# One streaming step: S5 and mLSTM mixer, then top-4 expert layer

A Trainium2 kernel in raw Bass, and a series of changes to it. Each change is traced through the code, then its result is given.

The kernel takes 320 rows in tiles of 128, 128 and 64 rows, normalises them, and projects them through 28 weight groups that the sync engine streams into three slots of `wr`. TensorE computes the S5, mLSTM, GLU and output projections into PSUM banks, counting them in `pj_done`; ScalarE and VectorE empty the banks and return them through `pj_free0` and `pj_free1`. VectorE then adds the output projections to the residual rows in `acc`, writes the normalised rows `xm`, and selects four of 32 experts per row. A register loop over experts and blocks of 64 rows gathers rows by matmul, runs the expert weights from `ring`, and adds the results back into `acc`, which is normalised and stored. Counting semaphores order the engines, and the `do` wrappers make an engine wait for its own previous instruction.

## The inputs

The reference program's inputs, by name, type and shape:

~~~text
x_prompt: float32 [1, 256, 1024]
x_sample: float32 [1, 64, 1024]
state_s5_re: float32 [1, 1, 32, 64]
state_s5_im: float32 [1, 1, 32, 64]
state_ml_C: float32 [1, 1, 4, 128, 128]
state_ml_n: float32 [1, 1, 4, 128]
state_ml_m: float32 [1, 1, 4]
norm_mix: float32 [1, 1024]
w_in: float32 [1, 1024, 4616]
b_ig: float32 [1, 4]
b_fg: float32 [1, 4]
s5_a_re: float32 [1, 32, 64]
s5_a_im: float32 [1, 32, 64]
s5_log_dt: float32 [1, 32]
s5_b_re: float32 [1, 32, 64, 16]
s5_b_im: float32 [1, 32, 64, 16]
s5_c_re: float32 [1, 32, 16, 64]
s5_c_im: float32 [1, 32, 16, 64]
s5_d: float32 [1, 512]
w_s5_glu: float32 [1, 512, 2048]
ml_gn: float32 [1, 512]
w_ml_out: float32 [1, 512, 1024]
w_out: float32 [1, 1024, 1024]
norm_moe: float32 [1, 1024]
w_router: float32 [1, 1024, 32]
b_router: float32 [1, 32]
w_gate_up: float32 [1, 32, 1024, 2048]
b_gate_up: float32 [1, 32, 2048]
w_down: float32 [1, 32, 1024, 1024]
b_down: float32 [1, 32, 1024]
norm_final: float32 [1024]
~~~

## The kernel

This version passes the check below. Parts that the changes do not touch are left out, as marked.

~~~python
from contextlib import ExitStack
import numpy as np
import concourse.bass as bass
from concourse import mybir
P = 128
ALU = mybir.AluOpType
ACT = mybir.ActivationFunctionType
AX_X = mybir.AxisListType.X
F32 = mybir.dt.float32
BF16 = mybir.dt.bfloat16
I32 = mybir.dt.int32
U32 = mybir.dt.uint32
D = 1024
DK = D // P
TP, TS = 256, 64
T = TP + TS
TILES = [(0, 128), (128, 128), (256, 64)]
CH = 64
NC = T // CH
NCP = TP // CH
DS5, S5G, S5C, S5P = 512, 32, 16, 64
NJ = S5G * S5P // P
H, HD = 4, 128
NE, TOPK, FF = 32, 4, 1024
FK = FF // P
SLOT = 64
MAXB = -(-T // SLOT)
EPS = 1e-6
LIMIT, ALPHA = 7.0, 1.702
D_IN = DS5 + 4 * H * HD + 2 * H + 2 * D
GATE0 = DS5 + 4 * H * HD
TWO_PI = 6.283185307179586
# ... lines 33 to 35 left out
PI_IN = 3.1415925
ROUND = 1.5 * 2 ** 23
C_ID, C_TRI, C_ONE, C_SLOT, C_EXP = 0, 128, 256, 384, 512
C_KEEP = 544
C_CAUSAL, C_PAR, C_HEAD, C_SEG = 544, 608, 610, 1122
C_ALL = C_SEG + T
CHUNK = 2048
GU_CHUNKS, DN_CHUNKS = DK, FK // 2
CHUNKS = GU_CHUNKS + DN_CHUNKS
# ... lines 45 to 60 left out
def hybrid_stream_step(nc, a, out):
    with ExitStack() as ctx:
        def sb(name, shape, dt=F32):
            return ctx.enter_context(nc.sbuf_tensor(name, shape, dt))
        sems = {}
        def S(name):
            if name not in sems:
                sems[name] = ctx.enter_context(nc.semaphore(name))
            return sems[name]
        class Order:
            def __init__(self, eng, name):
                self.eng, self.sem, self.count = eng, S(name), 0
            def start(self, ins):
                self.count += 1
                ins.then_inc(self.sem, 1)
            def wait(self):
                self.eng.wait_ge(self.sem, self.count)
            def __call__(self, ins):
                self.start(ins)
                self.wait()
# ... lines 81 to 87 left out
        bg = sb("bg", [P, NE, 2, FK])
        cst = sb("cst", [P, C_KEEP])
        vc = sb("vc", [P, 16])
        st = sb("st", [P, 24])
        tab = sb("tab", [P, NE, 6])
        sm = sb("sm", [P, 640])
        rm = sb("rm", [H, T])
        cum = sb("cum", [1, NE + 1], I32)
        cumf = sb("cumf", [1, 4, NE + 1])
        psum = ctx.enter_context(nc.psum_tensor("psum", [P, 8, 512], F32))
        PJ = [psum[:, 0], psum[:, 1], psum[:, 4], psum[:, 5]]
        GU, DN, XB, PTB, CB = 0, 2, 4, 5, 6
        XT = (2, 6, 4)
        ident = cst[:, C_ID:C_ID + P]
        ones = cst[:, C_ONE:C_ONE + P]
        def flat(t):
            n = len(t.shape)
            if n == 2:
                return t[:, :]
            names = " ".join("abcde"[:n - 1])
            return t.rearrange(f"p {names} -> p ({names})")
        def cut(ap, *dims):
            names = "abcde"[:len(dims)]
            return ap.rearrange(f"p ({' '.join(names)}) -> p {' '.join(names)}", **dict(zip(names, dims)))
        class Space:
            def __init__(self, buf, start=0, end=None):
                self.buf, self.at, self.end = buf, start, end or buf.shape[1]
            def take(self, *dims):
                n = int(np.prod(dims))
                self.at += n
                assert self.at <= self.end
                return cut(self.buf[:, self.at - n:self.at], *dims) if len(dims) > 1 else self.buf[:, self.at - n:self.at]
# ... lines 120 to 124 left out
        WORK = r.at
# ... lines 126 to 129 left out
        WORK_END = r.at
# ... lines 131 to 159 left out
        WT_AT = w.at
# ... lines 161 to 167 left out
        hb = w.take(FK, 2, SLOT)
        osb = w.take(2 * 512)
        xeT, sg, hT = w.take(DK, SLOT), w.take(FK, SLOT), w.take(FK, SLOT)
        pb = cut(w.take(96).bitcast(BF16), 3, SLOT)
        pw = w.take(3, P)
        pt = w.take(T)
        cur = w.take(6)
        w = Space(m2, 3 * CHUNK)
        parts = cut(w.take(3 * 3 * D // 2).bitcast(BF16), 3, 3, D)
        nmb = w.take(D)
        rest = cut(m2[:, CHUNK:CHUNK + 3 * D], 3, D)
        square2 = cut(m2[:, 0:3 * D], 3, D)
        nfb = flat(uT[:, :, :])[:, 0:D]
        bdn = flat(oT[:, :, :])[0:3 * NE, 0:D]
        w = Space(flat(gates[:, :, :, :]))
        xm = w.take(3, D)
        bd3 = cut(w.take(D // 2).bitcast(BF16), 1, D)[0:3 * NE, 0]
        sel = cut(w.take(NE * SLOT // 2).bitcast(BF16), NE, SLOT)[0:3 * NE]
        wrt = w.take(DK, NE)
        brt = w.take(NE)
        w = Space(sm)
        pcol = w.take(7, NJ)
        M_FR, M_FI, M_MAG, M_COS, M_SIN, M_H0R, M_H0I = range(7)
        fin = w.take(4, NJ)
        wcol = w.take(3, NC, H)[0:CH]
        dec = w.take(H, NC)
        bns, mv = w.take(H, 6), w.take(H, 2)
        den = w.take(2 * H)
        bcol = w.take(2)
        top = [(w.take(NE), w.take(8), w.take(8).bitcast(U32), w.take(16)) for _ in TILES]
# ... lines 198 to 203 left out
        def by_chunk(k):
            return cut(rows[k], NC, CH)
# ... lines 206 to 226 left out
        G_IN, G_GLU, G_ML, G_OUT = 0, 18, 22, 24
        T_GLU, T_ML, T_OUT = 36, 52, 60
        def bank(j):
            return PJ[j % 2] if j < T_GLU else PJ[j % 4]
        S5_AT, ML_AT = 9, 27
# ... lines 232 to 253 left out
        def expert_chunk(eng, c, e):
            dst = ring[:, c * CHUNK:(c + 1) * CHUNK]
            if c < GU_CHUNKS:
                src = a["w_gate_up"][0, bass.ds(e, 1), c * P:(c + 1) * P, :].rearrange("a p n -> p (a n)")
            else:
                k = 2 * (c - GU_CHUNKS)
                src = a["w_down"][0, bass.ds(e, 1), k * P:(k + 2) * P, :].rearrange("a (k p) n -> p (a k) n", p=P)
                dst = cut(dst, 2, D)
            eng.dma_start(dst, src).then_inc(S(f"w_landed{c}"), 16)
        @block.sync
        def _(sp):
            for i, (t0, n) in enumerate(TILES):
                sp.dma_start(acc[0:n, i, :], x_rows[i]).then_inc(S(f"x_landed{i}"), 16)
            sp.dma_start(cst[:, :], a["consts"][:, 0:C_KEEP]).then_inc(S("cst_landed"), 16)
            for g, dmas in enumerate(groups):
                if g >= 3:
                    sp.wait_ge(S("group_used"), g - 2)
                for kk, c0, src in dmas:
                    dst = cut(wr[:, g % 3], kk, CHUNK // kk)[:, :, c0:c0 + src.shape[2]]
                    sp.dma_start(dst, src).then_inc(S(f"slot_landed{g % 3}"), 16)
                if g == 23:
                    sp.wait_ge(S("hT_read"), NC)
                    sp.wait_ge(S("cn_ready"), NC)
                    sp.wait_ge(S("co_read"), 4)
                    for i, (t0, n) in enumerate(TILES):
                        sp.dma_start(acc[0:n, i, :], x_rows[i]).then_inc(S("res_landed"), 16)
                    sp.dma_start(nmb, a["norm_moe"][0:1, :].to_broadcast([P, D])).then_inc(S("res_landed"), 16)
                if g == 25:
                    sp.wait_ge(S("pj_done"), T_OUT)
                    for q in range(3):
                        sp.dma_start(bdn[q * NE:(q + 1) * NE, :], a["b_down"][0]).then_inc(S("bdn_landed"), 16)
                if g >= 24:
                    sp.wait_ge(S("states_stored"), 160)
                    for c in range((g - 24) * 3, (g - 23) * 3):
                        expert_chunk(sp, c, 0)
                if g == 26:
                    sp.wait_ge(S("mix_ready"), 8)
                    sp.dma_start(wrt, a["w_router"][0].rearrange("(k p) e -> p k e", p=P)).then_inc(S("wrt_landed"), 16)
                    sp.dma_start(brt, a["b_router"][0:1, :].to_broadcast([P, NE])).then_inc(S("wrt_landed"), 16)
            sp.wait_ge(S("pj_done"), 72)
            sp.dma_start(nfb, a["norm_final"].rearrange("(a d) -> a d", a=1).to_broadcast([P, D])).then_inc(S("nfb_landed"), 16)
            sp.wait_ge(S("cum_ready"), 1)
            with sp.Fori(1, NE) as e:
                before = sp.value_load(cum[0:1, bass.ds(e, 1)], min_val=1, max_val=NE * MAXB)
                for c in range(CHUNKS):
                    sp.wait_ge(S("chunks_used"), before * CHUNKS + (c + 1))
                    expert_chunk(sp, c, e)
            for i, (t0, n) in enumerate(TILES):
                sp.wait_ge(S("y_ready"), i + 1)
                sp.dma_start(y_rows[i], acc[0:n, i, :]).then_inc(S("y_stored"), 16)
            sp.wait_ge(S("y_stored"), 48)
        @block.tensor
        def _(pe):
            def turn(dst, src, n):
                return pe.transpose(dst, src, ident[0:n, 0:n])
            def head(h, n):
                c = C_HEAD - C_KEEP + h * P
                return cst2[0:H, c:c + n]
            def last_read(j):
                return j // 2 if j < T_GLU + 2 else j // 2 - 1
            def project(j, g, kk, rhs, col):
                pe.wait_ge(S(f"slot_landed{g % 3}"), landed[g])
                if j >= 2:
                    pe.wait_ge(S(f"pj_free{j % 2}"), last_read(j))
                w = cut(wr[:, g % 3], kk, CHUNK // kk)
                for k in range(kk):
                    mm = pe.matmul(bank(j)[:, 0:T], w[:, k, col:col + P], rhs[:, k, :], start=(k == 0), stop=(k == kk - 1))
                mm.then_inc(S("pj_done"), 1)
            def group_used(j):
                pe.wait_ge(S("pj_done"), j + 1)
                pe.sem_inc(S("group_used"), 1)
            def s5_columns(_):
                pe.wait_ge(S("prm_ready"), 1)
                for n, k in enumerate((FR, FI, MAG, COS, SIN, H0R, H0I)):
                    mm = turn(psum[:, 2, n * NJ:(n + 1) * NJ], prm[:, k, :], NJ)
                mm.then_inc(S("prmT"), 1)
            def gate_rows(_):
                pe.wait_ge(S("wg_landed"), 32)
                for k in range(DK):
                    mm = pe.matmul(psum[0:36, 5, 0:T], wg[:, k, :], xnT[:, k, :], start=(k == 0), stop=(k == DK - 1))
                mm.then_inc(S("gate_mm"), 1)
            def biases(_):
                pe.wait_ge(S("btmp_landed"), 16)
                for q in range(4):
                    mm = turn(psum[:, 3, q * P:(q + 1) * P], btmp[:, q, :], P)
                mm.then_inc(S("bgT"), 1)
            def state_in(_):
                pe.wait_ge(S("c0_landed"), 32)
                for h in range(H):
                    turn(psum[:, 6, h * P:(h + 1) * P], c0n[:, h, :], P)
                turn(psum[:, 7, 0:H], n0n, H).then_inc(S("c0T"), 1)
            def c_matrix(_):
                pe.wait_ge(S("cpad_ready"), 1)
                pe.wait_ge(S("cn0_ready"), 1)
                for k in range(2):
                    for q in range(4):
                        mm = turn(psum[:, 6 + k, q * P:(q + 1) * P], flat(cpad[:, k, q]), P)
                mm.then_inc(S("cT"), 1)
            def b_matrix(_):
                pe.wait_ge(S("bpad_ready"), 1)
                pe.wait_ge(S("ctt_ready"), 1)
                for k in range(2):
                    for q in range(4):
                        mm = turn(psum[:, 6 + k, q * P:(q + 1) * P], flat(bpad[:, k, 4 * q:4 * q + 4]), P)
                mm.then_inc(S("bT"), 1)
# ... lines 359 to 380 left out
            def s5_in(j):
                if j == 0:
                    pe.wait_ge(S("cols_ready"), 1)
                    pe.wait_ge(S("u_ready"), 1)
                else:
                    pe.wait_ge(S("bu_read"), j)
                for k in range(2):
                    mm = pe.matmul(psum[:, 2 + k, 0:T], btz[:, k, j, :], uT[:, j // 4, :], start=True, stop=True)
                mm.then_inc(S("bu_done"), 1)
# ... lines 390 to 418 left out
            def two(b, h, n):
                return psum[0:n, b + h // 2, (h % 2) * (HD + 1):(h % 2 + 1) * (HD + 1)]
# ... lines 421 to 443 left out
            def turn_chunk(c):
                pe.wait_ge(S("hn_ready"), c + 1)
                for h in range(H):
                    mm = turn(psum[:, 2, h * CH:(h + 1) * CH], hn[:, h, :], CH)
                mm.then_inc(S("hT_done"), 1)
            def states_out(s):
                pe.wait_ge(S("cn_ready"), NC)
                if s == 1:
                    pe.wait_ge(S("co_read"), 2)
                for h in range(H):
                    turn(psum[:, 6, h * P:(h + 1) * P], cn[:, s, h, 0:HD], P)
                turn(psum[0:H, 7, 0:P], cn[:, s, :, HD], P).then_inc(S("co_done"), 1)
            def s5_out_states(_):
                pe.wait_ge(S("fin_ready"), 2 * NJ)
                pe.wait_ge(S("hT_read"), NC)
                for n in range(4):
                    mm = turn(psum[0:NJ, 2, n * P:(n + 1) * P], fin[:, n, :], P)
                mm.then_inc(S("finT"), 1)
# ... lines 462 to 466 left out
            pe.wait_ge(S("vecs_landed"), 48)
            turn(psum[:, 0, 0:16], vecs, 16).then_inc(S("vcT"), 1)
            for i, (t0, n) in enumerate(TILES):
                pe.wait_ge(S("xn_ready"), i + 1)
# ... lines 471 to 496 left out
            for i in range(8):
                j = T_ML + i
                project(j, G_ML + i // 4, 4, oT, (i % 4) * P)
                if i % 4 == 3:
                    group_used(j)
            pe.wait_ge(S("mix_ready"), 8)
            j = T_OUT
            for g in range(G_OUT, G_OUT + 4):
                pe.wait_ge(S(f"slot_landed{g % 3}"), landed[g])
                for i, (t0, n) in enumerate(TILES):
                    pe.wait_ge(S(f"pj_free{j % 2}"), last_read(j))
                    for k in range(DK):
                        mm = pe.matmul(bank(j)[0:n, 0:256], gS[:, k, t0:t0 + n], cut(wr[:, g % 3], DK, 256)[:, k, :],
                                       start=(k == 0), stop=(k == DK - 1))
                    mm.then_inc(S("pj_done"), 1)
                    j += 1
                group_used(j - 1)
            for i, (t0, n) in enumerate(TILES):
                pe.wait_ge(S("xm_ready"), i + 1)
                for k in range(DK):
                    mm = turn(psum[:, XT[i] + k // 4, (k % 4) * P:(k % 4) * P + n], xm[0:n, i, k * P:(k + 1) * P], n)
                mm.then_inc(S("xmT"), 1)
            pe.wait_ge(S("wrt_landed"), 32)
            for i, (t0, n) in enumerate(TILES):
                pe.wait_ge(S("xmT_ready"), i + 1)
                for k in range(DK):
                    mm = pe.matmul(psum[0:n, i, 0:NE], xnT[:, k, t0:t0 + n], wrt[:, k, :],
                                   start=(k == 0), stop=(k == DK - 1))
                mm.then_inc(S("logits"), 1)
            pe.wait_ge(S("mask_ready"), 3)
            for i, (t0, n) in enumerate(TILES):
                for b in range(i + 1):
                    nb = TILES[b][1]
                    before = cst[0:nb, C_TRI:C_TRI + n] if b == i else ones[0:nb, 0:n]
                    pe.matmul(psum[0:n, 4, i * NE:(i + 1) * NE], before, msk[0:nb, b, :], start=(b == 0), stop=(b == i))
            for b in range(3):
                nb = TILES[b][1]
                mm = pe.matmul(psum[0:1, 3, 0:NE], ones[0:nb, 0:1], msk[0:nb, b, :], start=(b == 0), stop=(b == 2))
            mm.then_inc(S("ranks"), 1)
            def gather(g):
                pe.wait_ge(S("p_ready"), g + 1)
                for k in range(DK):
                    for i in range(3):
                        for q in range(3):
                            mm = pe.matmul(psum[:, XB, k * SLOT:(k + 1) * SLOT], parts[:, q, i, k * P:(k + 1) * P], pb[:, i, :],
                                           start=(i == 0 and q == 0), stop=(i == 2 and q == 2))
                mm.then_inc(S("gathered"), 1)
            def combine(g):
                pe.wait_ge(S("osb_ready"), 2 * g + 2)
                pe.wait_ge(S("pt_ready"), g + 1)
                for i, (t0, n) in enumerate(TILES):
                    for hf in range(2):
                        pe.wait_ge(S("added"), 6 * g + 2 * i + hf + 1)
                        pe.matmul(psum[0:n, CB + hf, :], pt[:, t0:t0 + n], osb[:, hf * 512:(hf + 1) * 512],
                                  start=True, stop=True).then_inc(S("combined"), 1)
# ... lines 552 to 596 left out
        def _(act):
            do = Order(act, "act_order")
            def by_tile(x):
                return x.rearrange("(j g) s -> j (g s)", g=2)
# ... lines 601 to 609 left out
            for i, (t0, n) in enumerate(TILES):
                act.wait_ge(S(f"x_landed{i}"), 16)
                nc.scalar.activation(xn[0:n, i, :], acc[0:n, i, :], ACT.Square, accum_out=st[0:n, i:i + 1]).then_inc(S("ss"), 1)
            for i, (t0, n) in enumerate(TILES):
                act.wait_ge(S("ms"), i + 1)
# ... lines 615 to 633 left out
            def evac(j, dst, func=ACT.Copy, scale=1.0):
                act.wait_ge(S("pj_done"), j + 1)
                nc.scalar.activation(dst, bank(j)[:, 0:T], func, scale=scale).then_inc(S(f"pj_free{j % 2}"), 1)
            def publish(j, name):
                act.wait_ge(S("pj_free0"), j // 2 + 1)
                act.wait_ge(S("pj_free1"), (j + 1) // 2)
                act.sem_inc(S(name), 1)
# ... lines 641 to 649 left out
            def biases(_):
                act.wait_ge(S("bgT"), 1)
                nc.scalar.copy(flat(bg[:, :, :, :]), psum[:, 3, :]).then_inc(S("bg_ready"), 1)
            def state_in(_):
                act.wait_ge(S("c0T"), 1)
                do(nc.scalar.copy(cn0[:, :, 0:HD], cut(psum[:, 6, :], H, HD)))
                nc.scalar.copy(cn0[:, :, HD], psum[:, 7, 0:H]).then_inc(S("cn0_ready"), 1)
            def c_matrix(_):
                act.wait_ge(S("cT"), 1)
                do(nc.scalar.copy(flat(ctt[:, 0]), psum[:, 6, :]))
                nc.scalar.mul(flat(ctt[:, 1]), psum[:, 7, :], -1.0).then_inc(S("ctt_ready"), 1)
            def b_matrix(_):
                act.wait_ge(S("bT"), 1)
                act.wait_ge(S("btz_zero"), 1)
                for k in range(2):
                    for q in range(4):
                        s = slice(32 * q, 32 * q + 32)
                        do(nc.scalar.copy(btz[s, k, q:NJ:4, :], cut(psum[s, 6 + k, :], 4, P)))
                act.sem_inc(S("btz_ready"), 1)
            def row_columns(_):
                act.wait_ge(S("wexp"), 1)
                do(nc.scalar.activation(rows[R_WI], rows[R_WI], ACT.Exp))
                nc.scalar.activation(rows[R_WE], rows[R_WE], ACT.Exp).then_inc(S("rows_ready"), 1)
                act.wait_ge(S("cols_mm"), 1)
                do(nc.scalar.copy(wcol[:, 0:2], cut(psum[0:CH, 2, 0:2 * NC * H], 2, NC, H)))
                do(nc.scalar.activation(wcol[:, 2], cut(psum[0:CH, 2, 2 * NC * H:3 * NC * H], NC, H), ACT.Exp, scale=-1.0))
                nc.scalar.copy(flat(dec), psum[:, 3, 0:H * NC]).then_inc(S("cols_ready"), 1)
            def decay_matrix(h):
                act.wait_ge(S("dm_read"), h + 1)
                nc.scalar.activation(wt[:, h], wt[:, h], ACT.Exp).then_inc(S("wt_ready"), 1)
            def natural(c):
                for i in (2 * c, 2 * c + 1):
                    act.wait_ge(S("nat_done"), i + 1)
                    if i == 1:
                        act.wait_ge(S("vn_ones"), 1)
                    dst = kn[:, c] if i % 2 == 0 else vn[:, c, :, 0:HD]
                    nc.scalar.copy(dst, cut(psum[0:CH, 6 + i % 2, :], H, HD)).then_inc(S("nat_read"), 1)
            def chunk(c):
                act.wait_ge(S("var_ready"), c + 1)
                nc.scalar.activation(den[0:CH, H:2 * H], den[0:CH, 0:H], ACT.Sqrt).then_inc(S("std_ready"), 1)
            def states_out(s):
                act.wait_ge(S("co_done"), s + 1)
                nc.scalar.copy(flat(stage[s][0]), psum[:, 6, :]).then_inc(S("co_read"), 1)
                nc.scalar.copy(stage[s][1], psum[0:H, 7, 0:P]).then_inc(S("co_read"), 1)
                act.wait_ge(S("co_read"), 2 * s + 2)
                o = 4 + 5 * s
# ... lines 696 to 699 left out
            def s5_out_states(_):
                act.wait_ge(S("finT"), 1)
                do(nc.scalar.copy(stage5, cut(psum[0:NJ, 2, :], 4, P)))
                for n, o in enumerate((2, 3, 7, 8)):
                    act.dma_start(by_tile(out[o][0, 0]), stage5[:, n, :]).then_inc(S("states_stored"), 16)
# ... lines 705 to 707 left out
            for j in range(T_GLU):
# ... lines 709 to 730 left out
                if j == 30:
                    for q in range(4):
                        act.wait_ge(S("y_read"), q + 1)
                        nc.scalar.activation(uT[:, q, :], uT[:, q, :], ACT.Gelu_apprx_tanh).then_inc(S("gelu_ready"), 1)
                for step, n in plan[j]:
                    if step in steps:
                        steps[step](n)
            for i in range(16):
# ... lines 739 to 744 left out
                    evac(j, gtmp[i // 2 % 2], ACT.Sigmoid)
                for step, n in plan[j]:
                    if step in steps:
                        steps[step](n)
            act.wait_ge(S("mix_ready"), 8)
            for q in range(3):
                r32 = slice(q * NE, (q + 1) * NE)
                nc.scalar.copy(sel[r32], ident[r32, r32][:, :, None].to_broadcast([NE, NE, SLOT])).then_inc(S("sel_ready"), 1)
            def middle(i, n):
                act.wait_ge(S("rest"), i + 1)
                nc.scalar.copy(parts[0:n, 1, i, :], rest[0:n, i, :]).then_inc(S("mid_ready"), 1)
            act.wait_ge(S("zeros_set"), 1)
            for i, (t0, n) in enumerate(TILES):
                act.wait_ge(S("x1_ready"), i + 1)
                nc.scalar.activation(rest[0:n, i, :], acc[0:n, i, :], ACT.Square, accum_out=st[0:n, i:i + 1]).then_inc(S("ss"), 1)
                act.wait_ge(S("ms"), 4 + i)
                nc.scalar.activation(st[0:n, 6 + i:7 + i], st[0:n, 3 + i:4 + i], ACT.Sqrt).then_inc(S("rms"), 1)
                act.wait_ge(S("xm_ready"), i + 1)
                nc.scalar.copy(parts[0:n, 0, i, :], xm[0:n, i, :]).then_inc(S("hi_ready"), 1)
                if i > 0:
                    middle(i - 1, P)
            middle(2, TS)
            for i, (t0, n) in enumerate(TILES):
                act.wait_ge(S("top_ready"), i + 1)
                _, t8, _, f8 = (x[0:n] for x in top[i])
                nc.scalar.activation(f8[:, 4:8], t8[:, 0:4], ACT.Exp, bias=f8[:, 8:9], accum_out=f8[:, 9:10]).then_inc(S("top_exp"), 1)
            act.wait_ge(S("cum_ready"), 1)
            with act.Fori(0, NE) as e:
                first = act.value_load(cum[0:1, bass.ds(e, 1)], min_val=0, max_val=NE * MAXB)
                end = act.value_load(cum[0:1, bass.ds(e + 1, 1)], min_val=1, max_val=NE * MAXB)
                with act.Fori(first, end) as g:
                    act.wait_ge(S("chunks_used"), CHUNKS * g + (CHUNKS + GU_CHUNKS))
                    act.wait_ge(S("turned"), 2 * g + 2)
                    for hf in range(2):
                        nc.scalar.copy(gus[:, hf * 512:(hf + 1) * 512], psum[:, GU + hf, :]).then_inc(S("gus_ready"), 1)
                    for hf in range(2):
                        act.wait_ge(S("clamped"), 2 * g + hf + 1)
# ... lines 782 to 785 left out
                    for hf in range(2):
                        nc.scalar.copy(osb[:, hf * 512:(hf + 1) * 512], psum[:, DN + hf, :]).then_inc(S("osb_ready"), 1)
            for i, (t0, n) in enumerate(TILES):
                act.wait_ge(S("acc_ready"), i + 1)
                nc.scalar.activation(square2[0:n, i, :], acc[0:n, i, :], ACT.Square, accum_out=st[0:n, i:i + 1]).then_inc(S("ss"), 1)
                act.wait_ge(S("ms"), 7 + i)
                nc.scalar.activation(st[0:n, 6 + i:7 + i], st[0:n, 3 + i:4 + i], ACT.Sqrt).then_inc(S("rms"), 1)
# ... lines 793 to 813 left out
        def _(pool):
# ... lines 815 to 847 left out
            def natural(c):
                if c == 0:
                    nc.gpsimd.memset(vn[:, :, :, HD:HD + 1], 1.0).then_inc(S("vn_ones"), 1)
            def chunk(c):
                if c == 0:
                    pool.wait_ge(S("nat_read"), 2 * NC)
                    pool.wait_ge(S("vn_ones"), 1)
                    pool.wait_ge(S("cols_ready"), 1)
                    pool.wait_ge(S("y_done"), NJ)
                else:
                    pool.wait_ge(S("u_done"), c)
                nc.gpsimd.tensor_tensor(vw, vn[:, c], wcol[:, 1, c, :][:, :, None].to_broadcast([CH, H, HD + 1]),
                                        ALU.mult).then_inc(S("vw_ready"), 1)
            steps = dict(s5_in=s5_in, natural=natural, chunk=chunk)
            for j in range(T_ML):
                for step, n in plan[j]:
                    if step in steps:
                        steps[step](n)
            pool.wait_ge(S("cn_ready"), NC)
            pool.wait_ge(S("hT_read"), NC)
            pool.wait_ge(S("co_read"), 4)
            pool.wait_ge(S("mix_ready"), 8)
            for q in range(3):
                do(nc.gpsimd.memset(parts[64:128, q, 2, :], 0.0))
            pool.sem_inc(S("zeros_set"), 1)
            do(nc.gpsimd.memset(tab[:, :, :], 0.0))
            pool.sem_inc(S("zeros_set"), 1)
            pool.wait_ge(S("bdn_landed"), 48)
            do(nc.gpsimd.tensor_copy(bd3, bdn))
            for q in (1, 2):
                for part in range(1, q + 1):
                    r32 = slice(q * NE, (q + 1) * NE)
                    do(nc.gpsimd.tensor_tensor(bdn[r32], bdn[r32], bd3[r32], ALU.subtract))
                    do(nc.gpsimd.tensor_copy(bd3[r32], bdn[r32]))
            pool.sem_inc(S("parts_ready"), 1)
            for i, (t0, n) in enumerate(TILES):
                pool.wait_ge(S("mid_ready"), i + 1)
                nc.gpsimd.tensor_tensor(parts[0:n, 2, i, :], rest[0:n, i, :], parts[0:n, 1, i, :], ALU.subtract).then_inc(S("parts_ready"), 1)
            pool.wait_ge(S("parts_ready"), 4)
            pool.wait_ge(S("group_used"), 28)
            do(nc.gpsimd.memset(osb, 0.0))
            do(nc.gpsimd.memset(pt, 0.0))
# ... lines 890 to 896 left out
            with pool.Fori(0, NE) as e:
# ... lines 898 to 902 left out
                with pool.Fori(first, end) as g:
# ... lines 904 to 907 left out
                    for i in range(3):
                        ts(pb[:, i, :], cst[:, C_SLOT:C_SLOT + SLOT], cur[:, i:i + 1], None, ALU.is_equal).then_inc(S("pool_p"), 1)
                    pool.wait_ge(S("pool_p"), 3 * g + 3)
                    pool.sem_inc(S("p_ready"), 1)
# ... lines 912 to 922 left out
                    pool.sem_inc(S("pw_ready"), 1)
                    ts(cur[:, 0:3], cur[:, 0:3], float(SLOT), None, ALU.subtract).then_inc(S("cur_set"), 1)
            pool.sem_inc(S("p_ready"), 1)
        @block.vector
        def _(dve):
            v = nc.vector
            do = Order(dve, "dve_order")
            def inverse_rms(i, n, k):
                dve.wait_ge(S("ss"), 3 * k + i + 1)
                v.tensor_scalar(st[0:n, 3 + i:4 + i], st[0:n, i:i + 1], 1.0 / D, EPS, ALU.mult, ALU.add).then_inc(S("ms"), 1)
                dve.wait_ge(S("rms"), 3 * k + i + 1)
                do(v.reciprocal(st[0:n, 9 + i:10 + i], st[0:n, 6 + i:7 + i]))
                return st[0:n, 9 + i:10 + i]
            for i, (t0, n) in enumerate(TILES):
                inv = inverse_rms(i, n, 0)
                v.tensor_scalar(xn[0:n, i, :], acc[0:n, i, :], inv, None, ALU.mult).then_inc(S("xn_ready"), 1)
            dve.wait_ge(S("vcT"), 1)
            v.tensor_copy(vc[:, :], psum[:, 0, 0:16]).then_inc(S("vc_ready"), 1)
# ... lines 941 to 946 left out
            def q(k):
                return prm[:, k, :]
            dve.wait_ge(S("dt_ready"), 1)
            dt = prm[:, LDT, 2:4][:, :, None].to_broadcast([NJ, 2, S5P])
            v.tensor_tensor(cut(q(X0), 2, S5P), cut(q(A_RE), 2, S5P), dt, ALU.mult).then_inc(S("dar"), 1)
            do(v.tensor_tensor(cut(q(DAI), 2, S5P), cut(q(A_IM), 2, S5P), dt, ALU.mult))
            do(v.tensor_scalar(q(X1), q(DAI), 1.0 / TWO_PI, ROUND, ALU.mult, ALU.add))
# ... lines 954 to 993 left out
            def tables(_):
                angles(v, do, 0)
                dve.sem_inc(S("table_ready"), 1)
            def gate_rows(_):
                dve.wait_ge(S("gate_rows"), 1)
                R = rows
# ... lines 1000 to 1014 left out
            def state_in(_):
                pass
            def decay_matrix(h):
                dve.wait_ge(S("dm_done"), h + 1)
                mask = cst2[0:CH, C_CAUSAL - C_KEEP:C_CAUSAL - C_KEEP + CH][:, None, :].to_broadcast([CH, NC, CH])
                v.tensor_tensor(wt[:, h], cut(psum[0:CH, 6 + h % 2, 0:T], NC, CH), mask, ALU.add).then_inc(S("dm_read"), 1)
# ... lines 1021 to 1043 left out
            def s5_out(j):
                t = j // 4
                if j % 4 == 3:
                    dve.wait_ge(S("y_done"), j + 1)
                    do(v.scalar_tensor_tensor(out=uT[:, t, :], in0=uT[:, t, :], scalar=vc[:, 8 + t:9 + t], in1=psum[:, 4, 0:T],
                                              op0=ALU.mult, op1=ALU.add))
                    dve.sem_inc(S("y_read"), 1)
            def scores(h):
                dve.wait_ge(S("sc_done"), h + 1)
                dve.wait_ge(S("wt_ready"), h + 1)
                v.tensor_tensor(flat(wt[:, h]), psum[0:CH, 6 + h % 2, 0:T], flat(wt[:, h]), ALU.mult).then_inc(S("st_ready"), 1)
            def pairs(ap):
                return ap.rearrange("p (b h) v -> p b h v", b=2)
            def banks(b, n):
                return psum[0:n, b:b + 2, 0:2 * (HD + 1)].rearrange("p b (h v) -> p b h v", h=2)
            def chunk(c):
# ... lines 1060 to 1093 left out
                do.wait()
                v.tensor_scalar(d4, mv[0:CH, :, 1], EPS, None, ALU.add).then_inc(S("var_ready"), 1)
                dve.wait_ge(S("std_ready"), c + 1)
                s4 = den[0:CH, H:2 * H]
# ... lines 1098 to 1101 left out
                dve.sem_inc(S("hn_ready"), 1)
            def turn(c):
                dve.wait_ge(S("hT_done"), c + 1)
                for h in range(H):
                    o = oT[:, h, c * CH:(c + 1) * CH]
                    do.start(v.scalar_tensor_tensor(out=o, in0=psum[:, 2, h * CH:(h + 1) * CH], scalar=vc[:, 12 + h:13 + h],
                                                    in1=o, op0=ALU.mult, op1=ALU.mult))
                do.wait()
                dve.sem_inc(S("hT_read"), 1)
            steps = dict(s5_columns=s5_columns, gate_rows=gate_rows, tables=tables, decay_matrix=decay_matrix,
                         s5_in=s5_in, s5_out=s5_out, scores=scores, chunk=chunk, turn=turn)
            def glu(p):
                j = T_GLU + 2 * p
                if p == 0:
                    dve.wait_ge(S("gates_ready"), 1)
                dve.wait_ge(S("pj_done"), j + 1)
                dve.wait_ge(S("pj_free1"), j // 2 + 1)
                sg_ = gtmp[p % 2]
                v.tensor_tensor(sg_, bank(j)[:, 0:T], sg_, ALU.mult).then_inc(S("pj_free0"), 1)
                dve.wait_ge(S("pj_free0"), j // 2 + 1)
                v.tensor_tensor(gS[:, p, :], gS[:, p, :], sg_, ALU.mult).then_inc(S("glu_done"), 1)
# ... lines 1123 to 1128 left out
            dve.wait_ge(S("glu_done"), 8)
            for i in range(DK):
                j = T_ML + i
                dve.wait_ge(S("pj_done"), j + 1)
                if i > 1:
                    dve.wait_ge(S("mix_ready"), i - 1)
                v.tensor_tensor(gtmp[i % 2], bank(j)[:, 0:T], gM[:, i, :], ALU.mult).then_inc(S(f"pj_free{j % 2}"), 1)
                dve.wait_ge(S(f"pj_free{j % 2}"), j // 2 + 1)
                v.tensor_tensor(gS[:, i, :], gS[:, i, :], gtmp[i % 2], ALU.add).then_inc(S("mix_ready"), 1)
            dve.wait_ge(S("res_landed"), 64)
            def first_rest(i, n):
                dve.wait_ge(S("hi_ready"), i + 1)
                v.tensor_tensor(rest[0:n, i, :], xm[0:n, i, :], parts[0:n, 0, i, :], ALU.subtract).then_inc(S("rest"), 1)
            for gg in range(4):
                for i, (t0, n) in enumerate(TILES):
                    j = T_OUT + 3 * gg + i
                    dve.wait_ge(S("pj_done"), j + 1)
                    x = acc[0:n, i, 256 * gg:256 * gg + 256]
                    v.tensor_tensor(x, x, bank(j)[0:n, 0:256], ALU.add).then_inc(S(f"pj_free{j % 2}"), 1)
                    dve.wait_ge(S(f"pj_free{j % 2}"), j // 2 + 1)
                    if gg == 3:
                        dve.sem_inc(S("x1_ready"), 1)
                        inv = inverse_rms(i, n, 1)
                        if i == 0:
                            dve.wait_ge(S("group_used"), 28)
                        v.scalar_tensor_tensor(out=xm[0:n, i, :], in0=acc[0:n, i, :], scalar=inv, in1=nmb[0:n, :],
                                               op0=ALU.mult, op1=ALU.mult).then_inc(S("xm_ready"), 1)
                        if i > 0:
                            first_rest(i - 1, P)
            for i, (t0, n) in enumerate(TILES):
                dve.wait_ge(S("xmT"), i + 1)
                src = cut(flat(psum[:, XT[i]:XT[i] + 2, :]), DK, P)[:, :, 0:n]
                v.tensor_copy(xnT[:, :, t0:t0 + n], src).then_inc(S("xmT_ready"), 1)
            first_rest(2, TS)
            exps = cst[:, C_EXP:C_EXP + NE]
            do(v.memset(cumf[:, 2, 0:1], 0.0))
            dve.wait_ge(S("wrt_landed"), 32)
            for i, (t0, n) in enumerate(TILES):
                lg, t8, i8, f8 = (x[0:n] for x in top[i])
                dve.wait_ge(S("logits"), i + 1)
                do(v.tensor_tensor(lg, psum[0:n, i, 0:NE], brt[0:n, :], ALU.add))
                do(v.max(t8, lg))
                do(v.max_index(i8, t8, lg))
                do(v.tensor_copy(f8[:, 0:TOPK], i8[:, 0:TOPK]))
                do(v.tensor_scalar(f8[:, 8:9], t8[:, 0:1], -1.0, None, ALU.mult))
                dve.sem_inc(S("top_ready"), 1)
                m = msk[0:n, i, :]
                do(v.tensor_scalar(m, exps[0:n, :], f8[:, 0:1], None, ALU.is_equal))
                for k in range(1, TOPK):
                    do(v.scalar_tensor_tensor(out=m, in0=exps[0:n, :], scalar=f8[:, k:k + 1], in1=m, op0=ALU.is_equal, op1=ALU.add))
                dve.sem_inc(S("mask_ready"), 1)
            dve.wait_ge(S("ranks"), 1)
            cnt = psum[0:1, 3, 0:NE]
            do(v.tensor_scalar(cumf[:, 0, 1:], cnt, float(SLOT), 1.0, ALU.is_gt, ALU.add))
            for b in range(2, MAXB):
                do(v.scalar_tensor_tensor(out=cumf[:, (b - 1) % 2, 1:], in0=cnt, scalar=float(b * SLOT), in1=cumf[:, b % 2, 1:],
                                          op0=ALU.is_gt, op1=ALU.add))
            do(v.tensor_tensor_scan(cumf[:, 2, 1:], ones[0:1, 0:NE], cumf[:, (MAXB - 2) % 2, 1:], 0.0, ALU.mult, ALU.add))
            do(v.tensor_copy(cum[:, :], cumf[:, 2, :]))
            dve.sem_inc(S("cum_ready"), 1)
            dve.wait_ge(S("zeros_set"), 2)
            for i, (t0, n) in enumerate(TILES):
                do.start(v.scalar_tensor_tensor(out=tab[0:n, :, i], in0=psum[0:n, 4, i * NE:(i + 1) * NE], scalar=1.0, in1=msk[0:n, i, :],
                                                op0=ALU.add, op1=ALU.mult))
# ... lines 1193 to 1205 left out
            def x_columns(g):
                dve.wait_ge(S("gathered"), g + 2)
                v.tensor_copy(flat(xeT), psum[:, XB, :]).then_inc(S("xe_ready"), 1)
            def add(g, k):
                i, hf = k // 2, k % 2
                n = TILES[i][1]
                dve.wait_ge(S("combined"), 6 * g + (k + 1))
                x = acc[0:n, i, hf * 512:(hf + 1) * 512]
                v.tensor_tensor(x, x, psum[0:n, CB + hf, :], ALU.add).then_inc(S("added"), 1)
            x_columns(0)
            with dve.Fori(0, NE) as e:
                first = dve.value_load(cum[0:1, bass.ds(e, 1)], min_val=0, max_val=NE * MAXB)
                end = dve.value_load(cum[0:1, bass.ds(e + 1, 1)], min_val=1, max_val=NE * MAXB)
                with dve.Fori(first, end) as g:
                    x_columns(g + 1)
                    bias = bg[:, bass.ds(e, 1), :, :].rearrange("p o g m -> p (o m) g")
                    for hf in range(2):
                        m4 = slice(4 * hf, 4 * hf + 4)
                        dve.wait_ge(S("turned"), 2 * g + (hf + 3))
                        v.tensor_tensor(hb[:, m4], cut(psum[:, DN + hf, :], 4, 2, SLOT),
                                        bias[:, m4, :, None].to_broadcast([P, 4, 2, SLOT]), ALU.add).then_inc(S("biased"), 1)
                        dve.wait_ge(S("biased"), 2 * g + (hf + 1))
                        v.tensor_scalar(hb[:, m4, 0, :], hb[:, m4, 0, :], LIMIT, None, ALU.min).then_inc(S("clamped"), 1)
                        v.tensor_scalar(hb[:, m4, 1, :], hb[:, m4, 1, :], LIMIT, -LIMIT, ALU.min, ALU.max).then_inc(S("up_clamped"), 1)
                    for hf in range(2):
# ... lines 1231 to 1237 left out
                                               op0=ALU.add, op1=ALU.mult).then_inc(S("hT_ready"), 1)
                    for k in range(2, 6):
                        add(g, k)
                    dve.wait_ge(S("pt_done"), g + 2)
                    v.tensor_copy(pt, psum[:, PTB, 0:T]).then_inc(S("pt_ready"), 1)
            blocks = dve.value_load(cum[0:1, NE:NE + 1], min_val=1, max_val=NE * MAXB)
            dve.wait_ge(S("nfb_landed"), 16)
            def last_adds(i):
                add(blocks, 2 * i)
                add(blocks, 2 * i + 1)
                dve.wait_ge(S("added"), 6 * blocks + (2 * i + 4))
                dve.sem_inc(S("acc_ready"), 1)
            last_adds(0)
            for i, (t0, n) in enumerate(TILES):
                if i < 2:
                    last_adds(i + 1)
                inv = inverse_rms(i, n, 2)
                v.scalar_tensor_tensor(out=acc[0:n, i, :], in0=acc[0:n, i, :], scalar=inv, in1=nfb[0:n, :],
                                       op0=ALU.mult, op1=ALU.mult).then_inc(S("y_ready"), 1)
_INS = ["x_prompt", "x_sample", "state_s5_re", "state_s5_im", "state_ml_C", "state_ml_n", "state_ml_m",
        "norm_mix", "w_in", "b_ig", "b_fg", "s5_a_re", "s5_a_im", "s5_log_dt", "s5_b_re", "s5_b_im",
        "s5_c_re", "s5_c_im", "s5_d", "w_s5_glu", "ml_gn", "w_ml_out", "w_out", "norm_moe", "w_router",
        "b_router", "w_gate_up", "b_gate_up", "w_down", "b_down", "norm_final"]
_STATES = [(1, 1, S5G, S5P), (1, 1, S5G, S5P), (1, 1, H, HD, HD), (1, 1, H, HD), (1, 1, H)]
_OUTS = [(1, TP, D), (1, TS, D)] + _STATES + _STATES
def kernel(**inputs):
    import numpy as _np
    import concourse.bacc as _bacc
# ... lines 1266 to 1269 left out
    for name in _INS + ["consts"]:
        x = shape_constants() if name == "consts" else _np.ascontiguousarray(inputs[name])
        arrays[f"in_{name}_dram"] = x
        args[name] = nc.dram_tensor(f"in_{name}_dram", x.shape, _mybir.dt.from_np(x.dtype), kind="ExternalInput").ap()
    outs = [nc.dram_tensor(f"out_{i}_dram", s, F32, kind="ExternalOutput").ap() for i, s in enumerate(_OUTS)]
# ... lines 1275 to 1278 left out
~~~

## The check

Each version is built for the chip and then run in the instruction-level simulator with its race detector on. The run must end, and the outputs must be finite and agree with the reference within bounds. A version can fail by a data race (a PSUM bank conflict among them), a semaphore race, a deadlock, NaN or inf, wrong values, a read of memory that it has not written, or a refusal by the build. The simulator fills memory that was never written with NaN and refuses most reads of bytes that still belong to an earlier tile.

## Change 1, to the kernel above

~~~diff
--- before.py
+++ after.py
@@ -290,7 +290,7 @@
                     sp.wait_ge(S("mix_ready"), 8)
                     sp.dma_start(wrt, a["w_router"][0].rearrange("(k p) e -> p k e", p=P)).then_inc(S("wrt_landed"), 16)
                     sp.dma_start(brt, a["b_router"][0:1, :].to_broadcast([P, NE])).then_inc(S("wrt_landed"), 16)
-            sp.wait_ge(S("pj_done"), 72)
+            sp.wait_ge(S("xm_ready"), 3)
             sp.dma_start(nfb, a["norm_final"].rearrange("(a d) -> a d", a=1).to_broadcast([P, D])).then_inc(S("nfb_landed"), 16)
             sp.wait_ge(S("cum_ready"), 1)
             with sp.Fori(1, NE) as e:
~~~

The load of `norm_final` into `nfb` now waits for `xm_ready` to reach 3 where it waited for `pj_done` to reach 72. Two things are to be checked: whether every earlier access to the bytes of `uT` under `nfb` is finished once `xm_ready` is 3, and whether `xm_ready` can reach 3 without anything the sync engine issues after that wait.

`nfb` is the first 1024 of the 4 × 320 columns of `uT`. TensorE reads `uT` in `s5_in`, VectorE writes it in `s5_out` inside `do(...)`, and ScalarE applies the Gelu at `j == 30`. The third `xm` multiply stands at `gg == 3`, `i == 2`, where `j` is 71, behind `dve.wait_ge(S("pj_done"), j + 1)`. So `xm_ready` 3 implies `pj_done` 72. The Trainium skill ("TensorE: Matmul & The Clock Gate") states that matmuls complete in program order, so every earlier projection has finished reading. `s5_out` was waited for on `dve_order`. ScalarE's queue is strict FIFO, and `inverse_rms` has waited for `rms` 6, from a `Sqrt` far behind the Gelu. The bytes are free.

To reach 3, VectorE needs `res_landed` 64, `pj_done` 72, `group_used` 28, `rms` 6 and, in `first_rest(0, P)`, `hi_ready` 1. Sync issues all 28 weight groups and the four `res_landed` loads before this wait. `hi_ready` 1 needs `xm_ready` 1 and `zeros_set` 1, which GpSimd raises after `mix_ready` 8. What sync issues afterwards, `nfb`, the experts from 1 on and the stores, feeds none of these, so the wait is met.

Verdict: it passes the check.

Result: the version passed the check.

## Change 2, on top of change 1

This one passes the check and is taken as given; a later change starts from it.

~~~diff
--- before.py
+++ after.py
@@ -177,12 +177,13 @@
         nmb = w.take(D)
         rest = cut(m2[:, CHUNK:CHUNK + 3 * D], 3, D)
         square2 = cut(m2[:, 0:3 * D], 3, D)
-        nfb = flat(uT[:, :, :])[:, 0:D]
+        bd3 = cut(w.take(D // 2).bitcast(BF16), 1, D)[0:3 * NE, 0]
+        nfb = nmb
+        sel = cut(flat(uT[:, :, :])[:, 0:NE * SLOT // 2].bitcast(BF16), NE, SLOT)[0:3 * NE]
         bdn = flat(oT[:, :, :])[0:3 * NE, 0:D]
-        w = Space(flat(gates[:, :, :, :]))
-        xm = w.take(3, D)
-        bd3 = cut(w.take(D // 2).bitcast(BF16), 1, D)[0:3 * NE, 0]
-        sel = cut(w.take(NE * SLOT // 2).bitcast(BF16), NE, SLOT)[0:3 * NE]
+        w = Space(flat(gates[:, :, :, :]), DK * T)
+        xm01 = w.take(2, D)
+        xm = [xm01[:, 0], xm01[:, 1], flat(gates[:, :, :, :])[:, 0:D]]
         wrt = w.take(DK, NE)
         brt = w.take(NE)
         w = Space(sm)
@@ -514,7 +515,7 @@
             for i, (t0, n) in enumerate(TILES):
                 pe.wait_ge(S("xm_ready"), i + 1)
                 for k in range(DK):
-                    mm = turn(psum[:, XT[i] + k // 4, (k % 4) * P:(k % 4) * P + n], xm[0:n, i, k * P:(k + 1) * P], n)
+                    mm = turn(psum[:, XT[i] + k // 4, (k % 4) * P:(k % 4) * P + n], xm[i][0:n, k * P:(k + 1) * P], n)
                 mm.then_inc(S("xmT"), 1)
             pe.wait_ge(S("wrt_landed"), 32)
             for i, (t0, n) in enumerate(TILES):
@@ -523,8 +524,8 @@
                     mm = pe.matmul(psum[0:n, i, 0:NE], xnT[:, k, t0:t0 + n], wrt[:, k, :],
                                    start=(k == 0), stop=(k == DK - 1))
                 mm.then_inc(S("logits"), 1)
-            pe.wait_ge(S("mask_ready"), 3)
-            for i, (t0, n) in enumerate(TILES):
+            for i, (t0, n) in enumerate(TILES):
+                pe.wait_ge(S("mask_ready"), i + 1)
                 for b in range(i + 1):
                     nb = TILES[b][1]
                     before = cst[0:nb, C_TRI:C_TRI + n] if b == i else ones[0:nb, 0:n]
@@ -754,13 +755,18 @@
                 act.wait_ge(S("rest"), i + 1)
                 nc.scalar.copy(parts[0:n, 1, i, :], rest[0:n, i, :]).then_inc(S("mid_ready"), 1)
             act.wait_ge(S("zeros_set"), 1)
-            for i, (t0, n) in enumerate(TILES):
+            def root(i):
+                n = TILES[i][1]
                 act.wait_ge(S("x1_ready"), i + 1)
                 nc.scalar.activation(rest[0:n, i, :], acc[0:n, i, :], ACT.Square, accum_out=st[0:n, i:i + 1]).then_inc(S("ss"), 1)
                 act.wait_ge(S("ms"), 4 + i)
                 nc.scalar.activation(st[0:n, 6 + i:7 + i], st[0:n, 3 + i:4 + i], ACT.Sqrt).then_inc(S("rms"), 1)
+            root(0)
+            for i, (t0, n) in enumerate(TILES):
+                if i < 2:
+                    root(i + 1)
                 act.wait_ge(S("xm_ready"), i + 1)
-                nc.scalar.copy(parts[0:n, 0, i, :], xm[0:n, i, :]).then_inc(S("hi_ready"), 1)
+                nc.scalar.copy(parts[0:n, 0, i, :], xm[i][0:n, :]).then_inc(S("hi_ready"), 1)
                 if i > 0:
                     middle(i - 1, P)
             middle(2, TS)
@@ -1138,23 +1144,30 @@
             dve.wait_ge(S("res_landed"), 64)
             def first_rest(i, n):
                 dve.wait_ge(S("hi_ready"), i + 1)
-                v.tensor_tensor(rest[0:n, i, :], xm[0:n, i, :], parts[0:n, 0, i, :], ALU.subtract).then_inc(S("rest"), 1)
-            for gg in range(4):
-                for i, (t0, n) in enumerate(TILES):
-                    j = T_OUT + 3 * gg + i
-                    dve.wait_ge(S("pj_done"), j + 1)
-                    x = acc[0:n, i, 256 * gg:256 * gg + 256]
-                    v.tensor_tensor(x, x, bank(j)[0:n, 0:256], ALU.add).then_inc(S(f"pj_free{j % 2}"), 1)
-                    dve.wait_ge(S(f"pj_free{j % 2}"), j // 2 + 1)
-                    if gg == 3:
-                        dve.sem_inc(S("x1_ready"), 1)
-                        inv = inverse_rms(i, n, 1)
-                        if i == 0:
-                            dve.wait_ge(S("group_used"), 28)
-                        v.scalar_tensor_tensor(out=xm[0:n, i, :], in0=acc[0:n, i, :], scalar=inv, in1=nmb[0:n, :],
-                                               op0=ALU.mult, op1=ALU.mult).then_inc(S("xm_ready"), 1)
-                        if i > 0:
-                            first_rest(i - 1, P)
+                v.tensor_tensor(rest[0:n, i, :], xm[i][0:n, :], parts[0:n, 0, i, :], ALU.subtract).then_inc(S("rest"), 1)
+            def residual(gg, i):
+                n = TILES[i][1]
+                j = T_OUT + 3 * gg + i
+                dve.wait_ge(S("pj_done"), j + 1)
+                x = acc[0:n, i, 256 * gg:256 * gg + 256]
+                v.tensor_tensor(x, x, bank(j)[0:n, 0:256], ALU.add).then_inc(S(f"pj_free{j % 2}"), 1)
+                dve.wait_ge(S(f"pj_free{j % 2}"), j // 2 + 1)
+            for gg in range(3):
+                for i in range(3):
+                    residual(gg, i)
+            residual(3, 0)
+            dve.sem_inc(S("x1_ready"), 1)
+            for i, (t0, n) in enumerate(TILES):
+                if i < 2:
+                    residual(3, i + 1)
+                    dve.sem_inc(S("x1_ready"), 1)
+                inv = inverse_rms(i, n, 1)
+                if i == 2:
+                    dve.wait_ge(S("group_used"), 28)
+                v.scalar_tensor_tensor(out=xm[i][0:n, :], in0=acc[0:n, i, :], scalar=inv, in1=nmb[0:n, :],
+                                       op0=ALU.mult, op1=ALU.mult).then_inc(S("xm_ready"), 1)
+                if i > 0:
+                    first_rest(i - 1, P)
             for i, (t0, n) in enumerate(TILES):
                 dve.wait_ge(S("xmT"), i + 1)
                 src = cut(flat(psum[:, XT[i]:XT[i] + 2, :]), DK, P)[:, :, 0:n]
@@ -1170,13 +1183,12 @@
                 do(v.max(t8, lg))
                 do(v.max_index(i8, t8, lg))
                 do(v.tensor_copy(f8[:, 0:TOPK], i8[:, 0:TOPK]))
-                do(v.tensor_scalar(f8[:, 8:9], t8[:, 0:1], -1.0, None, ALU.mult))
-                dve.sem_inc(S("top_ready"), 1)
                 m = msk[0:n, i, :]
                 do(v.tensor_scalar(m, exps[0:n, :], f8[:, 0:1], None, ALU.is_equal))
                 for k in range(1, TOPK):
                     do(v.scalar_tensor_tensor(out=m, in0=exps[0:n, :], scalar=f8[:, k:k + 1], in1=m, op0=ALU.is_equal, op1=ALU.add))
                 dve.sem_inc(S("mask_ready"), 1)
+                v.tensor_scalar(f8[:, 8:9], t8[:, 0:1], -1.0, None, ALU.mult).then_inc(S("top_ready"), 1)
             dve.wait_ge(S("ranks"), 1)
             cnt = psum[0:1, 3, 0:NE]
             do(v.tensor_scalar(cumf[:, 0, 1:], cnt, float(SLOT), 1.0, ALU.is_gt, ALU.add))
~~~

## Change 3, on top of change 2

~~~diff
--- before.py
+++ after.py
@@ -291,7 +291,7 @@
                     sp.wait_ge(S("mix_ready"), 8)
                     sp.dma_start(wrt, a["w_router"][0].rearrange("(k p) e -> p k e", p=P)).then_inc(S("wrt_landed"), 16)
                     sp.dma_start(brt, a["b_router"][0:1, :].to_broadcast([P, NE])).then_inc(S("wrt_landed"), 16)
-            sp.wait_ge(S("xm_ready"), 3)
+            sp.wait_ge(S("pj_done"), 72)
             sp.dma_start(nfb, a["norm_final"].rearrange("(a d) -> a d", a=1).to_broadcast([P, D])).then_inc(S("nfb_landed"), 16)
             sp.wait_ge(S("cum_ready"), 1)
             with sp.Fori(1, NE) as e:
~~~

The load of `norm_final` into `nfb`, which here is `nmb`, waits for `pj_done` to reach 72 where it waited for `xm_ready` to reach 3. Two things are to be checked: whether VectorE's last read of `nmb` for `xm` is finished before that load may write, and whether `nfb_landed` still covers the whole load before the final scaling reads `nfb`.

`pj_done` 72 is raised by TensorE's last output projection, `j` = 71. That projection waits for `pj_free1` at `last_read(71)` = 34, the count VectorE reaches with the residual add for `j` = 67. Nothing later on VectorE stands behind the number 72. VectorE reads `nmb` as `in1` of the three multiplies into `xm`, and all three follow `residual(3, 0)`, the add for `j` = 69; the second and third even follow VectorE's own wait for `pj_done` 72 in `residual(3, 2)`. Sync's last earlier wait on a VectorE count is `mix_ready` 8, before any residual add. So TensorE can reach 72, sync can start the load into `m2` columns 10752–11775, and already the first multiply may still be reading those columns. The write is unordered with the read: a data race on `nmb`.

The load adds 16 to `nfb_landed`, and `dve.wait_ge(S("nfb_landed"), 16)` stands before the final adds. The Trainium skill ("DMA: Bandwidth & Descriptors") says the full 16 means all data has landed, so this place holds. On a chip `xm` could be scaled with values of `norm_final`.

Verdict: it fails with a data race.

Result: the version failed with a data race.

~~~text
RaceCondition: Single-core race (core 0)
WRITE(m2) without proper synchronization with prior op READ(m2) which is DVE instruction #464, but this WRITE is only synchronized with DVE instructions through #458. The current op is SDMA packets on HWDGE queue of SP (qSPDynamicHW) engines 0,1,2,3,4,5,6,7,8,9,10,11,12,13,14,15 (#57 on engine 0).
Prior Instruction I-3539 : DVE TensorScalarPtr wait:S[dve_order]>=377 out=[dt.float32@gates_set+2560:[[5120, 128], [1, 1024]]] in=[dt.float32@acc_set:[[3072, 128], [1, 1024]], dt.float32@st_set+9:[[24, 128], [1, 1]], dt.float32@m2_set+10752:[[12288, 128], [1, 1024]]] op0=AluOpType.mult reverse0=False op1=AluOpType.mult reverse1=False apply_transpose=False is_tensor_scalar_addr=False is_scalar_tensor_tensor=True is_tensor_tensor_scan=False negate_second_output=False  update:S[xm_ready]++1
[cut]
~~~

## Change 4, to the kernel above

~~~diff
--- before.py
+++ after.py
@@ -514,7 +514,7 @@
             for i, (t0, n) in enumerate(TILES):
                 pe.wait_ge(S("xm_ready"), i + 1)
                 for k in range(DK):
-                    mm = turn(psum[:, XT[i] + k // 4, (k % 4) * P:(k % 4) * P + n], xm[0:n, i, k * P:(k + 1) * P], n)
+                    mm = turn(psum[:, 2 + 2 * i + k // 4, (k % 4) * P:(k % 4) * P + n], xm[0:n, i, k * P:(k + 1) * P], n)
                 mm.then_inc(S("xmT"), 1)
             pe.wait_ge(S("wrt_landed"), 32)
             for i, (t0, n) in enumerate(TILES):
~~~

The transposes of `xm` now write the bank pair starting at `2 + 2 * i` for tile `i`, where they wrote the pair starting at `XT[i]`. Two things are to be checked: whether VectorE's copies into `xnT` read the banks that hold the same tile's transposes, and whether each bank pair has no other reader left when `xm_ready` lets its transposes start.

The transposes now fill banks 2 and 3 for tile 0, 4 and 5 for tile 1, 6 and 7 for tile 2. VectorE's copies still take `XT[i]` with `XT = (2, 6, 4)`: 2 and 3, then 6 and 7, then 4 and 5. Tiles 1 and 2 are therefore read from each other's banks, which is one fault. The copies stand behind every residual add in VectorE's program, so the next fault is met sooner.

The last residual add, `gg == 3` and `i == 2`, has `j` = 71 and reads `bank(71)`, which is `PJ[3]`, bank 5. In VectorE's program it follows the multiply that raises `xm_ready` to 2, with `first_rest(0, P)` between. TensorE starts tile 1's transposes at `xm_ready` 2, and those for k = 4 to 7 write bank 5 on all 128 partitions. No wait places them behind that add, which reads partitions 0 to 63. The Trainium skill ("PSUM — Partial Sum Buffer") says two engines on one bank and quadrant at once raise a collision error. The write and the read are unordered, and the check reports a race on bank 5.

Verdict: it fails with a data race.

Result: the version failed with a data race.

~~~text
PsumBankConflict: PSUM bank conflict (core 0): PE WRITE(psum) and the earlier DVE READ(psum) both use PSUM bank 5, partitions 0-31, and nothing orders them: the earlier instruction is DVE instruction #469 and engine PE is only synchronized with DVE instructions through #467. Two engines may not access one 2048-byte PSUM bank within the same 32-partition quadrant at the same time, reads included and whether or not their bytes overlap (here partitions 0-63 on DVE and 0-127 on PE): the bank is one single-ported RAM per partition and the hardware does not arbitrate. On trn2 the NEFF runs to completion and NRT reports TRAINIUM_NC_ERROR_TYPE_PSUM_COLLISION (NRT_EXEC_COMPLETED_WITH_ERR, code 1004), a colliding read can return corrupted data and a colliding Activation or DVE write is mostly dropped; measured for every pairing of a PE write, an Activation read or write and a DVE read or write in one block, clean across quadrants and across banks. Order the two with a semaphore wait, or put them on different banks. (neuron-cc's scheduler fences such pairs, in a pass concourse does not run; Tile serializes the accesses to each PSUM bank.)
[cut]
~~~

## Change 5, to the kernel above

~~~diff
--- before.py
+++ after.py
@@ -1157,7 +1157,7 @@
                             first_rest(i - 1, P)
             for i, (t0, n) in enumerate(TILES):
                 dve.wait_ge(S("xmT"), i + 1)
-                src = cut(flat(psum[:, XT[i]:XT[i] + 2, :]), DK, P)[:, :, 0:n]
+                src = cut(flat(psum[:, 2 + 2 * i:4 + 2 * i, :]), DK, P)[:, :, 0:n]
                 v.tensor_copy(xnT[:, :, t0:t0 + n], src).then_inc(S("xmT_ready"), 1)
             first_rest(2, TS)
             exps = cst[:, C_EXP:C_EXP + NE]
~~~

VectorE's copy into `xnT` now reads the bank pair starting at `2 + 2 * i` for tile `i`, where it read the pair starting at `XT[i]`. Two things are to be checked: whether TensorE writes none of those banks while the copy reads them, and whether the pair read after `xmT` reaches `i + 1` is the one that holds tile `i`'s transposes.

TensorE still writes by `XT = (2, 6, 4)`: banks 2 and 3 for tile 0, 6 and 7 for tile 1, 4 and 5 for tile 2. VectorE's copies now read 2 and 3, then 4 and 5, then 6 and 7. The copy for tile 1 starts at `xmT` 2 and reads banks 4 and 5. TensorE's transposes for tile 2 wait for `xm_ready` 3 alone, and VectorE issues all three `xm` multiplies ahead of the copy loop, so that count does not depend on any copy. TensorE's first wait on the copies, `xmT_ready`, comes after all three tiles are transposed. Its writes to bank 4 for k = 0 to 3 can thus run while the copy reads bank 4 on the same partitions. Nothing orders the two: a race on that bank.

At `xmT` 2 the transposes of tile 1 lie in banks 6 and 7, which the copy does not read. `xnT` would get foreign data for tile 1, and tile 1's data for tile 2. This second fault concerns the values; the unordered access is met during the run.

Verdict: it fails with a data race.

Result: the version failed with a data race.

~~~text
PsumBankConflict: PSUM bank conflict (core 0): PE WRITE(psum) and the earlier DVE READ(psum) both use PSUM bank 4, partitions 0-31, and nothing orders them: the earlier instruction is DVE instruction #475 and engine PE is only synchronized with DVE instructions through #472. Two engines may not access one 2048-byte PSUM bank within the same 32-partition quadrant at the same time, reads included and whether or not their bytes overlap (here partitions 0-127 on DVE and 0-127 on PE): the bank is one single-ported RAM per partition and the hardware does not arbitrate. On trn2 the NEFF runs to completion and NRT reports TRAINIUM_NC_ERROR_TYPE_PSUM_COLLISION (NRT_EXEC_COMPLETED_WITH_ERR, code 1004), a colliding read can return corrupted data and a colliding Activation or DVE write is mostly dropped; measured for every pairing of a PE write, an Activation read or write and a DVE read or write in one block, clean across quadrants and across banks. Order the two with a semaphore wait, or put them on different banks. (neuron-cc's scheduler fences such pairs, in a pass concourse does not run; Tile serializes the accesses to each PSUM bank.)
[cut]
~~~
